# A change to a kernel

A Trainium2 kernel in raw Bass. Each change is traced through the code before it is run; then its result is given, and at the end why.

## The inputs

From the reference program:

~~~python
D_MODEL = 1024
BATCH = 1
SEQ = 512
DEPTH = 2
N_MEM = 256
D_FF = 2816
EPS = 1e-6
ROPE_THETA = 10000.0
GLA_HEADS = 4
GLA_DK = 64
GLA_DV = 128
GLA_RANK = 16
GLA_TAU = 16.0
GLA_CHUNK = 64
GLA_WIDTH = GLA_HEADS * GLA_DV
S5_GROUP = 16
S5_WIDTH = D_MODEL - GLA_WIDTH
S5_GROUPS = S5_WIDTH // S5_GROUP
S5_STATE = 64
S5_DT_MIN = 0.001
S5_DT_MAX = 0.1
ATT_HEADS = 8
ATT_KV_HEADS = 2
ATT_HEAD_DIM = D_MODEL // ATT_HEADS
IDX_HEADS = 8
IDX_DIM = 64
TOPK_MAX = 256
Q_BLOCK = 128
XA_HEADS = 4
XA_HEAD_DIM = D_MODEL // XA_HEADS
N_EVEN = (DEPTH + 1) // 2
N_ODD = DEPTH // 2
EV_SIZES = (GLA_HEADS * GLA_DK, GLA_HEADS * GLA_DK, GLA_WIDTH, GLA_WIDTH, GLA_RANK, S5_WIDTH)
OD_SIZES = (ATT_HEADS * ATT_HEAD_DIM, ATT_KV_HEADS * ATT_HEAD_DIM, ATT_KV_HEADS * ATT_HEAD_DIM,
            IDX_HEADS * IDX_DIM, IDX_DIM, IDX_HEADS)
EV_IN = sum(EV_SIZES)
OD_IN = sum(OD_SIZES)
kernel_name = "hybrid_gla_s5_dsa_macaron_memxattn"
~~~

The reference program's inputs, by name, type and shape:

~~~text
x: float32 [1, 512, 1024]
mem: float32 [1, 256, 1024]
positions: int32 [1, 512]
ffn1_norm: float32 [2, 1024]
ffn1_w_gate: float32 [2, 1024, 2816]
ffn1_w_up: float32 [2, 1024, 2816]
ffn1_w_down: float32 [2, 2816, 1024]
mix_norm: float32 [2, 1024]
ev_w_in: float32 [1, 1024, 2064]
ev_w_out: float32 [1, 1024, 1024]
gla_w_alpha: float32 [1, 16, 256]
gla_b_alpha: float32 [1, 256]
gla_norm: float32 [1, 128]
s5_lambda_re: float32 [1, 32, 64]
s5_lambda_im: float32 [1, 32, 64]
s5_log_dt: float32 [1, 32]
s5_B_re: float32 [1, 32, 64, 16]
s5_B_im: float32 [1, 32, 64, 16]
s5_C_re: float32 [1, 32, 16, 64]
s5_C_im: float32 [1, 32, 16, 64]
s5_D: float32 [1, 32, 16]
s5_w_glu: float32 [1, 512, 512]
s5_b_glu: float32 [1, 512]
od_w_in: float32 [1, 1024, 2120]
od_w_out: float32 [1, 1024, 1024]
xa_norm: float32 [2, 1024]
mem_norm: float32 [1024]
xa_wq: float32 [2, 1024, 1024]
xa_wk: float32 [2, 1024, 1024]
xa_wv: float32 [2, 1024, 1024]
xa_wo: float32 [2, 1024, 1024]
ffn2_norm: float32 [2, 1024]
ffn2_w_gate: float32 [2, 1024, 2816]
ffn2_w_up: float32 [2, 1024, 2816]
ffn2_w_down: float32 [2, 2816, 1024]
final_norm: float32 [1024]
~~~

## The kernel

This version passes the check below. Parts that the changes do not touch are left out, as marked.

~~~python
from contextlib import ExitStack
import numpy as np
import concourse.bass as bass
from concourse import mybir
F32 = mybir.dt.float32
F32R = mybir.dt.float32r
I32 = mybir.dt.int32
ALU = mybir.AluOpType
ACT = mybir.ActivationFunctionType
AX = mybir.AxisListType
P = 128
T = 512
D = 1024
KC = D // P
MEM = 256
FF = 2816
FC = FF // P
# ... lines 18 to 42 left out
FFN_AT = [0, 125, 191, 315]
# ... lines 44 to 83 left out
def kv_free(l, t):
    if l and t == 0:
        return ("idx_acc", len(LOGITS))
    if l:
        return ("kv_out", 12 + t if t < 8 else 20 + (t - 8) // 2) if t < 8 or t % 2 == 0 else None
    return ("kv_out", t - 1) if 2 <= t < 8 else KV_FREE_0.get(t)
TAP_BANKS = [1, 0, 1]
WARM = 11
# ... lines 92 to 100 stand in the diff
SECOND_BANK = 1
HALF_T = T // 2
XQ_BASE, OD_BASE = [13, 36], 21
PAIRS = FFN_AT + XQ_AT + [EV_AT, OD_AT]
_SPLITS = [("n0", 8), ("h0", FC), ("n1", 8), ("y", 4), ("glu", 4), ("gla", 4), ("n2", 8), ("xa0", 8),
           ("n3", 8), ("h1", FC), ("n4", 8), ("h2", FC), ("n5", 8), ("att", 8), ("n6", 8), ("xa1", 8),
# ... lines 107 to 113 left out
LOGITS = [(qb, hd + e) for qb, hd in ((3, 0), (2, 0), (3, 2), (2, 2), (3, 4), (2, 4), (3, 6), (2, 6),
                                      (1, 0), (1, 2), (1, 4), (1, 6)) for e in range(2)]
LOGIT_TILES = range(3, 9)
# ... lines 117 to 156 left out
A_GAINED = 14 * T
# ... lines 158 to 161 left out
SEVEN_HELD = {"S1": 4, "S2": 6, "S4": 0, "S3": 2}
def seven_of(f, p):
    return SEVEN_BEFORE[f] + p - SEVEN[f]
def seven_at(f):
    return sorted(SEVEN).index(f)
def is_seven(b):
    return any(FFN_AT[f] + 2 * at <= b < FFN_AT[f] + 2 * FC for f, at in SEVEN.items())
def sevens_before(b):
    return sum(is_seven(x) for x in range(b))
def build_trunk(nc, xT, memT, pos, vecs, w_alpha, s5b, s5bt, s5c, blocks, mats, mask, rows, stream, out):
    with ExitStack() as ctx:
# ... lines 173 to 175 left out
        def S(name):
            if name not in sems:
                sems[name] = ctx.enter_context(nc.semaphore(name))
            return sems[name]
        ps = ctx.enter_context(nc.psum_tensor("ps", [P, 8, T], F32))
# ... lines 181 to 196 left out
        ones = sb("ones", [P, P])
# ... lines 198 to 237 left out
        def gain(n, k):
            return vec[:, V_GAIN + 8 * n + k:V_GAIN + 8 * n + k + 1]
# ... lines 240 to 252 left out
        def gate_up(p):
            g, u = (ps[:, BANKS[2 * (p % 2) + e], :] for e in range(2))
            return g[:, 0:HALF_T], g[:, HALF_T:T], u[:, 0:HALF_T], u[:, HALF_T:T]
        def kept(p, name):
            return {"c1": sq[:, p % 2, 0:HALF_T], "c5": sq[:, 0, HALF_T:T], "c2": sq[:, 1, HALF_T:T]}[name]
        second = ps[:, SECOND_BANK, 0:HALF_T]
        gained = ar[:, A_GAINED:A_GAINED + KC * T].rearrange("p (k t) -> p k t", k=KC)
        def quarter_of(i, j):
            return gained[:, 4 * (j - 1):4 * j, (i - 1) * HALF_T:i * HALF_T]
        token_sum = ps[:, 6:8, :].rearrange("p b (e t) -> p (b e) t", e=2)
        def held(f, name, part):
            at = SEVEN_HELD[name]
            return X[1 - NORM_TO[FFN_NORM[f]]][:, at:at + 2, part, :].rearrange("p a (e t) -> p a e t", e=2)
        def held_chunk(f, name, part, k):
            e = k % 2
            return X[1 - NORM_TO[FFN_NORM[f]]][:, SEVEN_HELD[name] + k // 2, part, e * HALF_T:(e + 1) * HALF_T]
        block = ctx.enter_context(nc.Block())
        @block.sync
        def _(sp):
# ... lines 272 to 295 left out
            def plain(first, end):
                n = (end - first) // 2
                with sp.Fori(0, n) as i:
                    for e in range(2):
                        for half in range(2):
                            reload(i * 2 + (first + e), (first + e) % 2, half)
                for b in range(first + 2 * n, end):
                    for half in range(2):
                        reload(b, b % 2, half)
            def seven(f, p):
                g, u, n = FFN_AT[f] + 2 * p, FFN_AT[f] + 2 * p + 1, 3 * (seven_of(f, p) - 1)
                again = p > SEVEN[f]
                sp.wait_ge(S("half_split"), g - 1)
                if again:
                    sp.wait_ge(S("w_sum"), n + 1)
                load(g, g % 2, 0)
                sp.wait_ge(S("half_split"), u - 1)
                load(u, u % 2, 0)
                if again:
                    sp.wait_ge(split_ready, g - 1)
                    sp.wait_ge(S("w_sum"), n + 2)
                else:
                    sp.wait_ge(split_ready, u - 1)
                load(u, u % 2, 1)
                sp.wait_ge(split_ready, u - 1 if again else g - 1)
                if again:
                    sp.wait_ge(S("w_sum"), n + 3)
                load(g, g % 2, 1)
            first = 2
            for f in sorted(SEVEN):
                plain(first, FFN_AT[f] + 2 * SEVEN[f])
                for p in range(SEVEN[f], FC + 1):
                    seven(f, p)
                first = FFN_AT[f] + 2 * FC + 2
            plain(first, N_BLOCKS)
# ... lines 331 to 334 left out
        def _(pool):
            def split(b, half):
# ... lines 337 to 343 left out
                if b in HIGH_ON_ACT:
                    pool.wait_ge(S("act_high"), 2 * HIGH_ON_ACT.index(b) + half + 1)
# ... lines 346 to 385 left out
            def seven_product(f, p):
                pool.wait_ge(S("silu"), FC * f + p + 1)
# ... lines 388 to 390 left out
            while b < N_BLOCKS:
                if is_seven(b):
                    f = max(g for g in SEVEN if FFN_AT[g] < b)
                    for p in range(SEVEN[f], FC):
                        if p - 2 >= SEVEN[f]:
# ... lines 396 to 408 left out
        def _(pe):
# ... lines 410 to 417 left out
            def mean_square(n):
                pe.wait_ge(*((S("ones_set"), 1) if n == 0 else (S("std_ready"), n)))
                def turn_over(count):
                    for _ in range(count):
                        pe.matmul(ps[:, 2, 0:P], ones[:], ones[:], start=True, stop=True)
                if n == 0:
                    pe.wait_ge(S("sq_added"), 8)
                    pe.matmul(ps[:, SSQ_BANK, :], ones[:], tg[:, 0, :], start=True, stop=True
                              ).then_inc(S("ssq_done"), 1)
                    return
                if n == 8:
# ... lines 429 to 431 left out
                    for tt in range(4):
                        pe.matmul(ps[:, MEAN_BANK + tt, 0:1], sq[:, 0, tt * P:(tt + 1) * P], ones[:, 0:1],
                                  start=True, stop=False)
                    turn_over(2)
                    for tt in range(4):
                        pe.wait_ge(S("sq_added"), 8 * n + 7 + tt // 2)
                        m = pe.matmul(ps[:, MEAN_BANK + tt, 0:1], tg[:, 0, tt * P:(tt + 1) * P], ones[:, 0:1],
# ... lines 439 to 466 left out
            def project(n, at, nt, x, free_sem, free_base, per, waits0, waits1, between=None, beside=None):
# ... lines 468 to 470 left out
                    pe.wait_ge(s, v)
                for k in range(KC):
                    if k == KC // 2 and n:
                        pe.wait_ge(split_ready, at + 2)
                    if n == 0 and k == 0:
                        pe.wait_ge(S("x_hi"), 1)
                        for t in range(2):
                            for _ in range(3 * t):
                                pe.matmul(ps[:, 7, 0:P], ones[:], ones[:], start=True, stop=True)
                            pe.wait_ge(S("quarter"), t + 1)
                            for s in range(2):
                                pe.matmul(ps[:, BANKS[t], :], W[:, t, s, 0:P], X[x][:, 0, 0, :],
                                          start=(s == 0), stop=False)
                        pe.wait_ge(S("x_lo"), 1)
                        for t in range(2):
                            pe.matmul(ps[:, BANKS[t], :], W[:, t, 0, 0:P], X[x][:, 0, 1, :], start=False, stop=False)
                        continue
# ... lines 488 to 508 left out
                full, first = (nt - 4) // 4, 1
                if per == 2 and nt < 8:
                    for t in range(4, nt):
                        tile(at + t, ((at + t) % 2, BANKS[t % 4]), x, (free_sem, free_base + 1))
                    return
                if between is not None:
                    for t in range(4, 8):
                        free = [(S("gate_ready"), free_base + 1), (S("up_ready"), free_base + 1),
                                (free_sem, free_base + 2), (free_sem, free_base + 2)][t - 4]
# ... lines 518 to 524 stand in the diff
                            tile(i * 4 + (at + t), ((at + t) % 2, BANKS[t]), x, (free_sem, need))
                for t in range(4 + 4 * full, nt):
                    tile(at + t, ((at + t) % 2, BANKS[t % 4]), x, (free_sem, free_base + t - 3))
            def ffn(f):
                n, at = FFN_NORM[f], FFN_AT[f]
                x, xo = NORM_TO[n], 1 - NORM_TO[n]
                w0 = [(S("h_ready"), 8 * (n - 1) + (3 if f == 2 else 6))] if n else []
                w1 = [(S("h_ready"), 8 * n)] if n else []
                project(n, at, 2 * SEVEN.get(f, FC), x, S("hid_done"), FC * f, 2, w0, w1,
                        (lambda: memory_norm(f // 2)) if f % 2 == 0 else None)
                if f in SEVEN:
                    for p in range(SEVEN[f], FC):
                        seven(f, p)
                dn = at + 2 * FC
                order = DOWN_FIRST_SEVEN if f in SEVEN else DOWN_FIRST
                def down_k(slot, d4, b, nn, start, stop):
                    at = order.index(nn) if start else nn
# ... lines 542 to 545 left out
                def down(b, slot, d4, lo, first):
                    pe.wait_ge(S("half_split"), b + 1)
                    pe.wait_ge(S("x_lo"), lo)
                    for i, nn in enumerate(order if first else range(8)):
# ... lines 550 to 552 left out
                        if first and nn == 0:
                            pe.wait_ge(S("std_ready"), n + 1)
                        if first and nn == 1 and f not in SEVEN:
                            pe.wait_ge(S("hid_done"), FC * (f + 1))
                        if first and nn == 1 and f in SEVEN:
                            pe.wait_ge(S("gate_ready"), FC * (f + 1) - 1)
                        if first and nn == 7 and f in SEVEN:
                            pe.wait_ge(S("gate_ready"), FC * (f + 1))
                        m = down_k(slot, d4, b, nn, first, False)
# ... lines 562 to 565 left out
                with pe.Fori(1, 5) as i:
# ... lines 567 to 580 left out
            def seven(f, p):
                x, at = NORM_TO[FFN_NORM[f]], FFN_AT[f] + 2 * p
                q, n = seven_of(f, p), 4 * seven_at(f)
                c11, c21, c12, _ = gate_up(p)
                first = p == SEVEN[f]
                def tokens(i, j):
                    t = slice((i - 1) * HALF_T, i * HALF_T)
# ... lines 588 to 603 left out
                if first:
                    pe.wait_ge(S("s_lo"), n + 1)
                product(c12, "T1", summed("S1"), start=True).then_inc(S("m_done"), 1)
                pe.wait_ge(S("u_lo"), 3 * q + 2)
                pe.wait_ge(S("m_kept"), 3 * q + 1)
                if first:
                    pe.wait_ge(S("s_lo"), n + 2)
                product(c21, "T2", summed("S2")).then_inc(S("m_done"), 1)
                pe.wait_ge(split_ready, at + 1)
                pe.wait_ge(S("m_kept"), 3 * q + 2)
                if first:
                    pe.wait_ge(S("s_lo"), n + 3)
                product(c12, "B22", summed("S4"), stop=True).then_inc(S("half_done"), 1)
                pe.wait_ge(S("half_split"), at + 2)
                pe.wait_ge(S("m_kept"), 3 * q + 3)
                if first:
                    pe.wait_ge(S("s_lo"), n + 4)
                product(c21, "T3", summed("S3")).then_inc(S("block_done"), 1)
                pe.wait_ge(split_ready, at + 2)
                if not first:
# ... lines 624 to 652 left out
            def memory_norm(l):
                pe.wait_ge(S("msq_added"), 8 * l + 8)
                pe.matmul(ps[:, 1, 0:MEM], ones[:], std[:, MEM:T], start=True, stop=True).then_inc(S("mssq_done"), 1)
# ... lines 656 to 719 left out
            def gla():
# ... lines 721 to 766 left out
                def mean(hd):
# ... lines 768 to 772 left out
                    pe.matmul(ps[:, hd % 2, :], ones[:], sq[:, hd % 2, :], start=True, stop=True
# ... lines 774 to 903 left out
            def logit_pair(j):
                qb, first = LOGITS[2 * j]
                nk = (qb + 1) * P
                pe.wait_ge(S("rope_done"), first // 2 + 2)
                if j >= 1:
                    pe.wait_ge(S("idx_acc"), 2 * j)
                for e in range(2):
                    r = slice(64 * e, 64 * e + 64)
                    pe.matmul(ps[:, e, 0:nk], Pt[10 + first // 2][r, qb * P:(qb + 1) * P],
                              Pt[14][r, 0:nk], start=True, stop=True).then_inc(S("logit_mm"), 1)
            def odd_inputs():
                od_values()
                for u in range(OD_TILES):
                    def beside(k):
                        if u in LOGIT_TILES and k in LOGIT_CHUNKS:
                            logit_pair(2 * (u - LOGIT_TILES[0]) + LOGIT_CHUNKS.index(k))
# ... lines 920 to 925 left out
                    elif u == 1:
                        free = (S("std_ready"), 6)
                    elif u < 6:
# ... lines 929 to 933 left out
            def attention(fill):
                def scores(i):
                    g, qb = UNITS[i]
                    nk = (qb + 1) * P
                    pe.wait_ge(S("rope_done"), OD_ORDER.index(8 + g) + 1)
# ... lines 939 to 1083 left out
                pe.wait_ge(S("proj_out"), 13)
                gla_alpha()
                values(EV_V_AT, 0, T, EV_V_BANKS)
                values(EV_V_AT, 1, T, EV_V_BANKS, lambda: s5_outputs(3))
                for q in range(2, 4):
                    values(EV_V_AT, q, T, EV_V_BANKS)
            kv_at = [0]
            pe.wait_ge(S("ones_set"), 1)
            for _ in range(WARM):
                pe.matmul(ps[:, 7, 0:P], ones[:], ones[:], start=True, stop=True)
            ffn(0)
            project(1, EV_AT, 4, 1, S("proj_out"), 0, 1,
                    [(S("h_ready"), 3)], [(S("h_ready"), 8)], beside=s5_beside)
            even_inputs()
            gla()
            out_proj(0, OUT_CHUNKS, [X_LO_GLU + k + 1 for k in range(4)] + [X_LO_GLA + k + 1 for k in range(4)],
                     [(S("gla_o"), 2)], beside=lambda t: kv_tile(0, 11 + t) if t < 5 else None)
            cross(0, 2, [(S("h_ready"), 14)], [(S("h_ready"), 16)])
            out_proj(1, [(0, k) for k in range(KC)], [X_LO_XA[0] + max(k + 1, 4) for k in range(8)], [])
# ... lines 1103 to 1119 left out
        def _(act):
            step = [0]
            def chain(ins, wait=True):
                step[0] += 1
                ins.then_inc(S("act_step"), 1)
                if wait:
# ... lines 1126 to 1131 stand in the diff
                    act.wait_ge(S("ones_set"), 1)
                    act.activation(col[:, 0:1], ones[:, 0:1], ACT.Square)
                    act.wait_ge(S("vec_in"), 16)
                    for k in range(KC):
                        if k in X_PIECES:
                            act.wait_ge(S(f"x_in{k}"), 16)
                        hi(X[to][:, k, 0, :], h[:, k, :], 0, scale=gain(0, k))
                        if k < 4:
                            half, q = k // 2, k % 2
                            c = quarter(half, q)
                            act.wait_ge(S(f"{'raw' if q else 'piece'}1{'ab'[half]}"), 16)
                            act.activation(W[:, 1, 0, c], raw[:, 1, c], ACT.Copy).then_inc(S("piece_high"), 1)
# ... lines 1144 to 1149 stand in the diff
                    if between is not None:
                        between(k)
                    act.wait_ge(S("h_ready"), 8 * (n - 1) + k + 1)
                    if to is not None:
                        if n in (1, 4, 5) and k >= 4:
                            f = {1: 0, 4: 1, 5: 2}[n]
# ... lines 1156 to 1158 left out
                        hi(X[to][:, k, 0, :], h[:, k, :], 0, scale=gain(n, k))
                    act.wait_ge(S("sq_added"), 8 * n + k - 1)
                    if n == 8 and k == KC - 1:
                        for e in range(2):
                            act.wait_ge(S("h_ready"), 8 * (n - 1) + k + 1 + e)
                            c = slice(e * T // 2, (e + 1) * T // 2)
                            act.activation(sq[:, k % 2, c], h[:, k, c], ACT.Square).then_inc(S("sq_ready"), 1)
# ... lines 1166 to 1185 stand in the diff
                act.wait_ge(S("ssq_done"), n + 1)
                if n >= 1:
                    act.wait_ge(S("rstd_ready"), n)
                if n == 8:
                    act.activation(std[:, 0:4], ps[:, MEAN_BANK:MEAN_BANK + 4, 0], ACT.Sqrt, bias=epsc[:, 0:1]
                                   ).then_inc(S("std_ready"), 1)
                    act.activation(h[:, Y_POOL[1], :], h[:, Y_POOL[1], :], ACT.Copy, scale=gain(8, Y_POOL[1]))
                    act.wait_ge(S("rstd_rows"), 2)
                    act.activation(tu[:, 0, :], ps[:, Y_BANKS[1], :], ACT.Copy).then_inc(S("y_rows"), 1)
# ... lines 1195 to 1203 left out
            def ffn(f, beside=None, behind=None):
                at, xo = FFN_AT[f], 1 - NORM_TO[FFN_NORM[f]]
                def silu(i, s):
                    act.wait_ge(S("gate_ready"), i * 2 + (FC * f + s + 1))
                    act.activation(sg[:, s, :], tg[:, s, :], ACT.Silu).then_inc(S("silu"), 1)
                def table(q):
                    sl = q % 2
                    m, c, sn = kv[:, 4 * sl * T:(4 * sl + 1) * T], kv[:, (4 * sl + 2) * T:(4 * sl + 3) * T], \
                        kv[:, (4 * sl + 3) * T:(4 * sl + 4) * T]
                    act.wait_ge(S("s5_turn"), q + 1)
                    if q >= 2:
                        act.wait_ge(S(f"tab_out{sl}"), 16)
                    chain(act.activation(sn, m, ACT.Sin, scale=TWO_PI_BELOW))
                    chain(act.activation(m, m, ACT.Abs))
# ... lines 1218 to 1253 stand in the diff
                        act.wait_ge(S("block_done"), used)
                    ch = [6, 7, 4, 5][d4]
                    act.activation(X[xo][:, ch:ch + 1, 0, :], hid[:, d, :], ACT.Copy).then_inc(S("x_hi"), 1)
                if f in SEVEN:
                    act.wait_ge(S("m_done"), 3 * SEVEN_BEFORE[f + 1])
# ... lines 1259 to 1261 left out
                for s in range(1 if f in SEVEN else 0, 2):
                    silu(last, s)
# ... lines 1264 to 1266 left out
                if f == 1:
                    for d in range(4, 20):
                        part(slice(d, d + 1), d % 4, dn + d - 3)
                        if d in TABLES_BEHIND:
                            tables(TABLES_BEHIND.index(d))
                else:
                    with act.Fori(1, 5) as i:
# ... lines 1274 to 1279 left out
            def sums_high(f, names):
                for name in names:
                    i = 4 * seven_at(f) + ["S1", "S2", "S4", "S3"].index(name)
                    act.wait_ge(S("s_sum"), i + 1)
                    if name in ("S4", "S3"):
# ... lines 1285 to 1292 stand in the diff
                        act.wait_ge(*raw_sem(f, p, name))
                        src = raw_of(f, name)
                    else:
                        if name == "T3":
                            act.wait_ge(S("w_sum3"), q + 1)
                        else:
                            act.wait_ge(S("w_sum"), 3 * q + ("T1", "T2", "T4").index(name) + 1)
                        src = weight_sum(name)
                    if name in ("B11", "T1", "T2"):
                        if p > at:
                            act.wait_ge(S("m_done"), 3 * (q - 1) + ("B11", "T1", "T2").index(name) + 1)
# ... lines 1304 to 1306 left out
                    act.activation(unit(f, name, 0), src, ACT.Copy).then_inc(S("u_hi"), 1)
                def keep(p, name):
                    q, i = seven_of(f, p), ("c1", "c5", "c2").index(name)
                    c11, c21, c12, c22 = gate_up(p)
                    act.wait_ge(S("m_done"), 3 * q + i + 1)
                    before = 3 * (q - 1) + {"c2": 1, "c5": 2, "c1": 0}[name]
# ... lines 1313 to 1325 stand in the diff
                for name in ("T3", "B21"):
                    high(at, name)
                for p in range(at, FC):
                    high(p, "T4")
                    if p > at:
                        silu((p - 1) // 2, (p - 1) % 2)
# ... lines 1332 to 1340 left out
            def memory_squares(l):
                m = area(A_MEM, 4 * T).rearrange("p (k m) -> p k m", m=MEM)
                act.wait_ge(S(f"mem_in{l}"), 16)
                for k in range(KC):
                    if k >= 2:
                        act.wait_ge(S("msq_added"), 8 * l + k - 1)
                    act.activation(sq[:, k % 2, 0:MEM], m[:, k, :], ACT.Square).then_inc(S("msq_ready"), 1)
            def memory(l):
                act.wait_ge(S("mssq_done"), l + 1)
                act.wait_ge(S("rstd_ready"), [1, 5][l])
                act.activation(std[:, 0:MEM], ps[:, 1, 0:MEM], ACT.Sqrt, bias=epsc[:, 0:1]
                               ).then_inc(S("mstd"), 1)
            def memory_split(l):
# ... lines 1354 to 1356 left out
                for k in range(KC):
                    act.activation(memX[:, k, 0, :], m[:, k, :], ACT.Copy).then_inc(S("mem_hi"), 1)
            def kv_out(l, t):
                act.wait_ge(S("block_done"), kv_block(l, t) + 1)
                if t < 8:
                    act.activation(KT[:, t, :], ps[:, kv_bank(l, t), 0:MEM], ACT.Copy
                                   ).then_inc(S("kv_out"), 1)
                elif t % 2 == 1:
                    quarter = (t - 8) // 2
                    act.activation(VM[:, :, quarter * MEM:(quarter + 1) * MEM],
                                   ps[:, kv_bank(l, t), :].rearrange("p (m d) -> p m d", m=2), ACT.Copy
                                   ).then_inc(S("kv_out"), 1)
            def gla_log():
# ... lines 1370 to 1378 left out
                chain(act.activation(g, g, ACT.Exp, scale=-1.0))
                act.activation(g, g, ACT.Ln, bias=1.0).then_inc(S("g_ln"), 1)
            def gla_decay():
                for p in range(2):
# ... lines 1383 to 1386 left out
                    act.activation(tg[:, p, :], bc, ACT.Exp, scale=1.0 / GLA_TAU).then_inc(S("g_eb"), 1)
                    act.activation(area(A_KINV + p * T), bc, ACT.Exp, scale=-1.0 / GLA_TAU).then_inc(S("g_einv"), 1)
                    act.activation(col[:, p * 8:p * 8 + 8], bc.rearrange("p (c i) -> p c i", i=64)[:, :, 63],
                                   ACT.Exp, scale=1.0 / GLA_TAU).then_inc(S("g_decay"), 1)
                for p in range(2):
                    act.wait_ge(S("g_rel"), p + 1)
                    act.activation(tu[:, p, :], tu[:, p, :], ACT.Exp, scale=-1.0 / GLA_TAU).then_inc(S("g_eend"), 1)
            def gla():
# ... lines 1395 to 1401 left out
                def root(hd):
# ... lines 1403 to 1405 left out
                    act.activation(std[:], ps[:, hd % 2, :], ACT.Sqrt, bias=epsc[:, 0:1], scale=float(KC)
# ... lines 1407 to 1409 left out
                for p in range(2):
                    act.activation(kend_t[:, :, p, :], ps[:, 6 + p, :].rearrange("p (t f) -> p t f", t=4), ACT.Copy
# ... lines 1412 to 1436 left out
            def weights_high(b):
                s = b % 2
                for half in range(2):
# ... lines 1440 to 1442 left out
                    act.activation(W[:, s, 0, c], raw[:, s, c], ACT.Copy).then_inc(S("act_high"), 1)
# ... lines 1444 to 1446 left out
            def s5_constants():
                act.wait_ge(S("th_ready"), 1)
                act.activation(tiny[:, 6, :], tiny[:, 5, :], ACT.Abs).then_inc(S("th_abs"), 1)
                act.activation(tiny[:, 8, :], tiny[:, 5, :], ACT.Sin).then_inc(S("th_trig"), 1)
                act.wait_ge(S("th_abs"), 1)
                act.activation(tiny[:, 7, :], tiny[:, 6, :], ACT.Sin, scale=-1.0, bias=epsc[:, 1:2]
                               ).then_inc(S("th_trig"), 1)
# ... lines 1454 to 1467 left out
            def s5_weights():
                for i in range(3):
                    act.wait_ge(S("s5_tr"), i + 1)
                    for c in range(2):
                        act.activation(b_in(i, c), ps[:, 6 + c, :], ACT.Copy).then_inc(S("s5_w"), 1)
# ... lines 1473 to 1476 left out
            def s5():
# ... lines 1478 to 1492 left out
                for tt in range(4):
                    act.activation(val[:, tt, :], ps[:, EV_V_BANKS[tt], :], ACT.Copy,
                                   scale=col[:, 16 + tt:17 + tt]).then_inc(S("gla_v"), 1)
# ... lines 1496 to 1506 left out
            def tables(i):
# ... lines 1508 to 1511 left out
                act.activation(c, c, ACT.Sin, scale=-1.0, bias=epsc[:, 1:2]).then_inc(S("tab"), 1)
            def swap(u):
# ... lines 1514 to 1520 left out
                for at in range(0, P, 2 * n):
                    for lo, up in ((at, at + n), (at + n, at)):
                        m = act.activation(ps[lo:lo + n, 6 + i % 2, :], ps[up:up + n, b, :], ACT.Copy)
                m.then_inc(S("rope_s"), 1)
            def odd_inputs():
# ... lines 1526 to 1530 left out
                for u in range(OD_TILES):
# ... lines 1532 to 1537 left out
                    if u == 0:
                        act.wait_ge(S("rcol_ready"), 2)
                        for tt in range(4):
                            act.wait_ge(S("wi_ready"), tt + 1)
                            act.activation(od_val[:, tt, :], ps[:, BANKS[tt], 0:2 * P],
                                           ACT.Copy, scale=col[:, 16 + tt:17 + tt]).then_inc(S("od_v"), 1)
            def attention(fill):
# ... lines 1545 to 1554 left out
                def normalise(i):
# ... lines 1556 to 1558 left out
                    for j in range(4):
                        m = act.activation(pr[j], pr[j], ACT.Copy, scale=col[:, c + 12 + j:c + 13 + j])
                    m.then_inc(S("att_p"), 1)
                def copy(i, kc):
# ... lines 1563 to 1566 left out
                    act.activation(area(A_PT + kc * T), ps[:, 6 + nt % 2, :], ACT.Copy).then_inc(S("att_t"), 1)
# ... lines 1568 to 1592 left out
            def cross(l):
                def exps(hd):
                    pb, c = A_XP + (hd % 2) * 2 * T, 16 * (hd % 2)
                    act.wait_ge(S("xa_nm"), 4 * l + hd + 1)
                    for qb in range(QB):
                        e = act.activation(area(pb + qb * MEM, MEM),
                                           ps[:, XS_BANKS[hd % 2] + qb // 2, (qb % 2) * MEM:(qb % 2 + 1) * MEM],
                                           ACT.Exp, scale=XA_DIM ** -0.5, bias=col[:, c + 4 + qb:c + 5 + qb],
                                           accum_out=col[:, c + 8 + qb:c + 9 + qb])
                    e.then_inc(S("xa_p"), 1)
                def copies(hd):
                    for mc in range(2):
                        act.wait_ge(S("xa_tr"), 8 * l + 2 * hd + mc + 1)
                        act.activation(split_p(hd, mc, 0), ps[:, BANKS[2 + mc], :], ACT.Copy).then_inc(S("xa_t"), 1)
                def value(hd):
                    if hd == 2:
                        act.wait_ge(S("block_done"), XQ_AT[l] + 8)
                    act.activation(split_v(hd, 0), value_of(hd), ACT.Copy).then_inc(S("xv_hi"), 1)
# ... lines 1611 to 1672 left out
        def _(dve):
# ... lines 1674 to 1681 left out
            def norm(n, factor, mm_sem, mm_base, banks):
                to = NORM_TO[n] if n < 8 else None
                def lower(k):
# ... lines 1685 to 1687 left out
                    dve.scalar_tensor_tensor(X[to][:, k, 1, :], h[:, k, :], gain(n, k),
# ... lines 1689 to 1707 left out
                else:
                    for k in range(KC):
                        if mm_sem is not None and k < 7:
                            dve.wait_ge(mm_sem, mm_base[0] + k + 1)
                        elif mm_sem is not None:
# ... lines 1713 to 1731 left out
                            add_square(k - 1)
                    if n < 8:
                        lower(KC - 1)
                        add_square(KC - 1)
                if 0 < n < 8:
# ... lines 1737 to 1749 stand in the diff
                    return
                dve.reciprocal(rstd[:], std[:]).then_inc(S("rstd_ready"), 1)
                dve.wait_ge(S("rstd_ready"), n + 1)
            def token_add(f, name):
                n = seven_at(f)
                i = ["S1", "S2", "S4", "S3"].index(name)
                dve.wait_ge(S("gained"), 13 * n + (13 if name == "S3" else 12))
                if name in ("S2", "S4"):
                    dve.wait_ge(S("s_lo"), 4 * n + i)
                left, right = {"S1": (token_sum, quarter_of(2, 1)), "S2": (token_sum, quarter_of(1, 1)),
# ... lines 1760 to 1765 stand in the diff
                                  held(f, name, 0).bitcast(F32), ALU.subtract).then_inc(S("s_lo"), 1)
            def norm_after_ffn(n, f):
                norm(n, 0.5, S("down_out"), (7 * f, FFN_AT[f] + FFN_BLOCKS), DOWN_BANKS)
            def norm_after_out(n, o):
                norm(n, 1.0, None, (None, o), [BANKS[t % 4] for t in range(8)])
            def ffn(f, beside=None, behind=None):
                at, xo = FFN_AT[f], 1 - NORM_TO[FFN_NORM[f]]
                def gate(i, s):
                    dve.wait_ge(S("block_done"), i * 4 + (at + 2 * s + 1))
                    dve.tensor_tensor(tg[:, s, :], ps[:, BANKS[2 * s], :], rstd[:], ALU.mult
                                      ).then_inc(S("gate_ready"), 1)
                    dve.wait_ge(S("block_done"), i * 4 + (at + 2 * s + 2))
                    dve.tensor_tensor(tu[:, s, :], ps[:, BANKS[2 * s + 1], :], rstd[:], ALU.mult
                                      ).then_inc(S("up_ready"), 1)
                    dve.wait_ge(S("up_ready"), i * 2 + (FC * f + s + 1))
                    dve.wait_ge(S("silu"), i * 2 + (FC * f + s + 1))
                    j = i * 2 + s
                    dst = hid[:, j:j + 1, :] if isinstance(i, int) else hid[:, bass.ds(j, 1), :]
                    dve.tensor_tensor(dst, sg[:, s:s + 1, :], tu[:, s:s + 1, :], ALU.mult
                                      ).then_inc(S("hid_done"), 1)
                def part(d, d4, count):
                    ch = [6, 7, 4, 5][d4]
                    dve.wait_ge(S("x_hi"), count)
                    dve.tensor_tensor(X[xo][:, ch:ch + 1, 1, :], hid[:, d, :],
                                      X[xo][:, ch:ch + 1, 0, :].bitcast(F32), ALU.subtract
                                      ).then_inc(S("x_lo"), 1)
# ... lines 1792 to 1826 stand in the diff
                    for d in range(4):
                        low_part(d)
                    for s in range(2):
                        gate(last, s)
                dve.wait_ge(S("hid_done"), FC * (f + 1))
                if beside is not None:
                    beside()
                if f == 0:
                    steps = s5_all_weights()
                    for d in range(4, 20):
                        part(slice(d, d + 1), d % 4, base + d + 1)
                        if 5 <= d < 19:
                            next(steps)
                elif f == 1:
                    for d in range(4, 20):
                        low_part(d)
                        if d in TABLES_BEHIND:
                            tables(TABLES_BEHIND.index(d))
                else:
                    with dve.Fori(1, 5) as i:
# ... lines 1847 to 1852 left out
            def seven(f, gate, low_part):
                at = SEVEN[f]
                def add(p, name):
# ... lines 1856 to 1865 left out
                    elif name == "T2":
# ... lines 1867 to 1880 left out
                def join(p, name):
# ... lines 1882 to 1887 left out
                    elif name == "C22":
# ... lines 1889 to 1897 left out
                    dve.wait_ge(S("hid_done"), FC * f + p - 1)
                    dve.tensor_tensor(tu[:, s, :], ps[:, BANKS[2 * s + 1], :], rstd[:], ALU.mult
                                      ).then_inc(S("up_ready"), 1)
                def gate_out(p):
                    s = p % 2
# ... lines 1903 to 1914 stand in the diff
                add(at, "T4")
                low(at, "T2")
                gate((at - 1) // 2, (at - 1) % 2)
                for p in range(at, FC):
                    more = p + 1 < FC
# ... lines 1920 to 1935 left out
                    if not more:
                        dve.wait_ge(S("hid_done"), FC * f + 4)
                        low_part(0)
                        low_part(1)
                join(FC - 1, "C11")
                last, s = FC - 1, (FC - 1) % 2
                gate_out(last)
                dve.wait_ge(S("up_ready"), FC * (f + 1))
                dve.wait_ge(S("silu"), FC * (f + 1))
                dve.tensor_tensor(hid[:, last, :], sg[:, s, :], tu[:, s, :], ALU.mult).then_inc(S("hid_done"), 1)
                low_part(2)
                low_part(3)
# ... lines 1948 to 1965 left out
            def memory_sum(l):
                so_far = ps[:, 1, MEM:T]
                for k in range(KC):
                    dve.wait_ge(S("msq_ready"), 8 * l + k + 1)
                    if k == 0:
                        ins = dve.tensor_copy(so_far, sq[:, 0, 0:MEM])
                    else:
                        dve.wait_ge(S("msq_added"), 8 * l + k)
                        ins = dve.tensor_tensor(std[:, MEM:T] if k == KC - 1 else so_far, so_far,
                                                sq[:, k % 2, 0:MEM], ALU.add)
                    ins.then_inc(S("msq_added"), 1)
            def memory(l):
                m = area(A_MEM, 4 * T).rearrange("p (k m) -> p k m", m=MEM)
                dve.wait_ge(S("mstd"), l + 1)
                chain(dve.reciprocal(std[:, MEM:T], std[:, 0:MEM]))
                for k in range(KC):
                    g = vec[:, V_MEMG + k:V_MEMG + k + 1]
                    dve.scalar_tensor_tensor(m[:, k, :], m[:, k, :], g, std[:, MEM:T], ALU.mult, ALU.mult
                                             ).then_inc(S("mem_n"), 1)
                dve.wait_ge(S("mem_n"), 8 * l + 8)
# ... lines 1986 to 2008 left out
            def s5_constants():
# ... lines 2010 to 2067 left out
            def turns(q):
                if q == 0:
                    dve.wait_ge(S("time_in"), 16)
                time = area(A_TIME).rearrange("p (j k) -> p j k", j=4)
                ph = sc5[:, C_PH + 4 * q:C_PH + 4 * q + 4].unsqueeze(2).to_broadcast([P, 4, NK])
                pl = sc5[:, C_PL + 4 * q:C_PL + 4 * q + 4].unsqueeze(2).to_broadcast([P, 4, NK])
                a, b = (kv[:, (4 * (q % 2) + i) * T:(4 * (q % 2) + i + 1) * T].rearrange("p (j k) -> p j k", j=4)
                        for i in range(2))
                chain(dve.tensor_tensor(a, time, ph, ALU.mult))
                chain(dve.tensor_scalar(b, a, MAGIC, MAGIC, ALU.add, ALU.subtract))
                chain(dve.tensor_tensor(a, a, b, ALU.subtract))
                chain(dve.tensor_tensor(b, time, pl, ALU.mult))
                chain(dve.tensor_tensor(a, a, b, ALU.add))
                chain(dve.tensor_scalar(b, a, MAGIC, MAGIC, ALU.add, ALU.subtract))
                dve.tensor_tensor(a, a, b, ALU.subtract).then_inc(S("s5_turn"), 1)
# ... lines 2083 to 2340 left out
            def odd_inputs():
# ... lines 2342 to 2344 left out
                for u in range(OD_TILES):
                    first = 4 * (u + 1 - LOGIT_TILES[0])
                    if u + 1 in LOGIT_TILES:
                        add_logit(first)
                        add_logit(first + 1)
                    def later_pair():
                        add_logit(first + 2)
                        add_logit(first + 3)
# ... lines 2353 to 2359 left out
                    elif 8 <= u < 14:
# ... lines 2361 to 2460 left out
            dve.memset(ones[:], 1.0 / D).then_inc(S("ones_set"), 1)
            dve.wait_ge(S("ones_set"), 1)
            dve.tensor_copy(ones_r[:], ones[:]).then_inc(S("ones_set"), 1)
# ... lines 2464 to 2498 left out
            for k in range(KC - len(Y_POOL)):
                dve.scalar_tensor_tensor(h[:, k, :], h[:, k, :], gain(8, k), ps[:, Y_BANKS[0], :], ALU.mult, ALU.mult
# ... lines 2501 to 2507 left out
def lay_out(inp):
# ... lines 2509 to 2519 left out
    def ffn(name, l):
        gate, up = wide(a[f"{name}_w_gate"][l]), wide(a[f"{name}_w_up"][l])
        add(np.stack([gate, up], axis=1).reshape(2 * FC, P, KC, P))
        down = rows_of(a[f"{name}_w_down"][l], 1).reshape(FC, P, 8, P)
        down[0] = down[0][:, DOWN_FIRST_SEVEN if 2 * l + (name == "ffn2") in SEVEN else DOWN_FIRST]
        add(down)
    def memory(l):
        wv = a["xa_wv"][l]
        return list(wide(a["xa_wk"][l])) + [
            b for quarter in range(4) for b in rows_of(wv[:, quarter * MEM:(quarter + 1) * MEM], 4)]
# ... lines 2530 to 2536 left out
    region = {f"{kind}{t}": b for kind, each in (("k", memory(0)), ("g", glu), ("o", outs)) for t, b in enumerate(each)}
# ... lines 2538 to 2551 left out
    for b in memory(1):
# ... lines 2553 to 2604 left out
~~~

## The check

Each version is built for the chip and then run in the instruction-level simulator with its race detector on. The run must end, and the outputs must be finite and agree with the reference within bounds. A version can fail by a data race, a semaphore race, a deadlock, NaN or inf, wrong values, a read of memory that it has not written, or a refusal by the build. The simulator fills memory that was never written with NaN and refuses most reads of bytes that still belong to an earlier tile.

## Change 1, to the kernel above

~~~diff
--- before.py
+++ after.py
@@ -92,9 +92,9 @@
 X_PIECES = [0, 1, 2, 3, 4, 6]
 NORM_TO = [0, 1, 1, 1, 0, 1, 1, 1]
 FFN_NORM = [0, 3, 4, 7]
-CONSTANTS_AT, TABLES_AT = [0, 2, 3, 4, 5], 6
+CONSTANTS_AT, TABLES_AT = [1, 2, 3, 5, 6], 7
 OUT_NORM = [2, 3, 6, 7]
-SEVEN = {1: 3, 3: 3}
+SEVEN = {0: 12, 1: 3, 2: 6, 3: 3}
 TABLES_BEHIND = (10, 16)
 SEVEN_BEFORE = {f: sum(FC - at for g, at in SEVEN.items() if g < f) for f in range(5)}
 SUM_BANKS = {"T1": 6, "T2": 7, "T4": 0}
@@ -518,7 +518,7 @@
                         tile(at + t, ((at + t) % 2, BANKS[t % 4]), x, free)
                     between()
                     first = 2
-                if full >= 1:
+                if full >= first:
                     with pe.Fori(first, 1 + full) as i:
                         for t in range(4):
                             need = (i * 2 + (t // 2 - 1) if per == 2 else i * 4 + (t - 3)) + free_base
@@ -1126,6 +1126,15 @@
                     act.wait_ge(S("act_step"), step[0])
             def hi(dst, src, count, **kw):
                 act.activation(dst, src, ACT.Copy, **kw).then_inc(S("x_hi"), 1)
+            def token_operands(n, k):
+                if k < 4:
+                    act.activation(gained[:, k, :], h[:, k, :], ACT.Copy, scale=gain(n, k)).then_inc(S("gained"), 1)
+                else:
+                    act.activation(gained[:, k, 0:HALF_T], h[:, k, 0:HALF_T], ACT.Copy, scale=gain(n, k)
+                                   ).then_inc(S("gained"), 1)
+                for c in {4: [] if n == 4 else [4], 5: [4, 5] if n == 4 else [5]}.get(k, [k] if k > 5 else []):
+                    act.activation(token_sum[:, c - 4, :], h[:, c, HALF_T:T], ACT.Copy, scale=gain(n, c)
+                                   ).then_inc(S("gained"), 1)
             def norm(n, between=None):
                 to = NORM_TO[n] if n < 8 else None
                 if n == 0:
@@ -1144,6 +1153,8 @@
                     for k in range(KC):
                         act.activation(area(k * T) if k else ps[:, SSQ_BANK, :], h[:, k, :], ACT.Square
                                        ).then_inc(S("sq_ready"), 1)
+                    for k in range(KC):
+                        token_operands(0, k)
                 if n == 8:
                     act.activation(tiny[:, 0, 0:1], epsc[:, 0:1], ACT.Sqrt)
                 for k in range(KC if n else 0):
@@ -1166,20 +1177,13 @@
                         continue
                     act.activation(sq[:, k % 2, :], h[:, k, :], ACT.Square).then_inc(S("sq_ready"), 1)
                     if n in FFN_NORM and FFN_NORM.index(n) in SEVEN:
-                        if k < 4:
-                            act.activation(gained[:, k, :], h[:, k, :], ACT.Copy, scale=gain(n, k)
-                                           ).then_inc(S("gained"), 1)
-                        else:
-                            act.activation(token_sum[:, k - 4, :], h[:, k, HALF_T:T], ACT.Copy, scale=gain(n, k)
-                                           ).then_inc(S("gained"), 1)
-                            act.activation(gained[:, k, 0:HALF_T], h[:, k, 0:HALF_T], ACT.Copy, scale=gain(n, k)
-                                           ).then_inc(S("gained"), 1)
+                        token_operands(n, k)
                 if n == 0:
                     act.wait_ge(S("eps_set"), 2)
                 if 0 < n < 8:
                     act.wait_ge(S("sq_added"), 8 * n + 8)
                     act.activation(X[1 - to][:, 0, 0, :], ps[:, SSQ_BANK, :], ACT.Copy).then_inc(S("ssq_hi"), 1)
-                if n in FFN_NORM and FFN_NORM.index(n) in SEVEN:
+                if n and n in FFN_NORM and FFN_NORM.index(n) in SEVEN:
                     sums_high(FFN_NORM.index(n), ("S1", "S2"))
                 if n == 8:
                     act.activation(h[:, Y_POOL[0], :], h[:, Y_POOL[0], :], ACT.Copy, scale=gain(8, Y_POOL[0]))
@@ -1218,36 +1222,10 @@
                     chain(act.activation(c, m, ACT.Sin, scale=-TWO_PI_BELOW, bias=epsc[:, 1:2]))
                     act.dma_start(s5_tables[q], kv[:, (4 * sl + 2) * T:(4 * sl + 4) * T]).then_inc(S(f"tab_out{sl}"), 16)
                 last = FC // 2 - 1
-                if f in SEVEN:
-                    seven(f, silu)
-                elif f == 0:
+                if f == 0:
                     act.dma_start(area(A_CRAW, 2 * T), s5c.rearrange("p c j o -> p (c j o)")).then_inc(S("s5c_in"), 16)
                     act.dma_start(area(A_BRAW, 2 * T), s5bt.rearrange("p c j o -> p (c j o)")).then_inc(S("b_raw"), 16)
-                    for i in range(last):
-                        for s in range(2):
-                            silu(i, s)
-                        if i == 0:
-                            memory_squares(0)
-                        if i == 1:
-                            memory(0)
-                        if i == CONSTANTS_AT[2]:
-                            s5_constants()
-                        if i >= TABLES_AT:
-                            table(i - TABLES_AT)
-                elif f == 2:
-                    for i in range(2):
-                        for s in range(2):
-                            silu(i, s)
-                        if i == 0:
-                            memory_squares(1)
-                    memory(1)
-                    with act.Fori(2, last) as i:
-                        for s in range(2):
-                            silu(i, s)
-                else:
-                    with act.Fori(0, last) as i:
-                        for s in range(2):
-                            silu(i, s)
+                seven(f, silu, table)
                 dn = at + 2 * FC
                 def part(d, d4, used):
                     if used is not None:
@@ -1285,8 +1263,17 @@
                         act.wait_ge(S("ssq_done"), FFN_NORM[f] + 1)
                     act.activation(held(f, name, 0), token_sum.rearrange("p (a e) t -> p a e t", e=2), ACT.Copy
                                    ).then_inc(S("s_hi"), 1)
-            def seven(f, silu):
+            def seven(f, silu, table):
                 at = SEVEN[f]
+                def aside(p):
+                    if f in (0, 2) and p == 1:
+                        memory_squares(f // 2)
+                    if f in (0, 2) and p == 3:
+                        memory(f // 2)
+                    if f == 0 and p == CONSTANTS_AT[2] + 1:
+                        s5_constants()
+                    if f == 0 and TABLES_AT <= p < TABLES_AT + 4:
+                        table(p - TABLES_AT)
                 def high(p, name):
                     q, b = seven_of(f, p), FFN_AT[f] + 2 * p
                     if name in ("B11", "B22", "B21"):
@@ -1313,13 +1300,18 @@
                     if before > 0:
                         act.wait_ge(S("m_joined"), before)
                     act.activation(kept(p, name), c12 if name == "c5" else c21, ACT.Copy).then_inc(S("m_kept"), 1)
-                sums_high(f, ("S4",))
-                silu(0, 0)
+                if f == 0:
+                    silu(0, 0)
+                    sums_high(f, ("S1", "S2", "S4"))
+                else:
+                    sums_high(f, ("S4",))
+                    silu(0, 0)
                 act.wait_ge(S("s_lo"), 4 * seven_at(f) + 3)
                 act.activation(token_sum, quarter_of(1, 1), ACT.Copy).then_inc(S("gained"), 1)
                 sums_high(f, ("S3",))
                 for p in range(1, at - 1):
                     silu(p // 2, p % 2)
+                    aside(p)
                 for name in ("B11", "T1", "T2", "B22"):
                     high(at, name)
                 silu((at - 1) // 2, (at - 1) % 2)
@@ -1737,13 +1729,8 @@
                     dve.wait_ge(S("ssq_hi"), n)
                     dve.tensor_tensor(X[1 - to][:, 0, 1, :], ps[:, SSQ_BANK, :], X[1 - to][:, 0, 0, :].bitcast(F32),
                                       ALU.subtract).then_inc(S("ssq_lo"), 1)
-                if n in FFN_NORM and FFN_NORM.index(n) in SEVEN:
-                    f = FFN_NORM.index(n)
-                    token_add(f, "S1")
-                    token_low(f, "S1")
-                    token_add(f, "S2")
-                    token_low(f, "S2")
-                    token_add(f, "S4")
+                if n and n in FFN_NORM and FFN_NORM.index(n) in SEVEN:
+                    first_sums(FFN_NORM.index(n))
                 dve.wait_ge(S("std_ready"), n + 1)
                 if n == 8:
                     dve.reciprocal(col[:, 0:4], std[:, 0:4]).then_inc(S("rstd_ready"), 1)
@@ -1760,6 +1747,12 @@
                                "S4": (quarter_of(1, 2), token_sum), "S3": (token_sum, quarter_of(2, 1))}[name]
                 dve.tensor_tensor(token_sum, left, right, ALU.add if name == "S1" else ALU.subtract
                                   ).then_inc(S("s_sum"), 1)
+            def first_sums(f):
+                token_add(f, "S1")
+                token_low(f, "S1")
+                token_add(f, "S2")
+                token_low(f, "S2")
+                token_add(f, "S4")
             def token_low(f, name):
                 dve.wait_ge(S("s_hi"), 4 * seven_at(f) + ["S1", "S2", "S4", "S3"].index(name) + 1)
                 dve.tensor_tensor(held(f, name, 1), token_sum.rearrange("p (a e) t -> p a e t", e=2),
@@ -1792,35 +1785,7 @@
                 def low_part(d):
                     part(slice(d, d + 1), d % 4, X_LO_HID[f] + d + 1)
                 last = FC // 2 - 1
-                if f in SEVEN:
-                    seven(f, gate, low_part)
-                elif f == 0:
-                    parts = s5_constants()
-                    for i in range(last):
-                        for s in range(2):
-                            gate(i, s)
-                        if i == 0:
-                            memory_sum(0)
-                        if i == 1:
-                            memory(0)
-                        if i in CONSTANTS_AT:
-                            next(parts)
-                        if i >= TABLES_AT:
-                            turns(i - TABLES_AT)
-                elif f == 2:
-                    for i in range(2):
-                        for s in range(2):
-                            gate(i, s)
-                        if i == 0:
-                            memory_sum(1)
-                    memory(1)
-                    with dve.Fori(2, last) as i:
-                        for s in range(2):
-                            gate(i, s)
-                else:
-                    with dve.Fori(0, last) as i:
-                        for s in range(2):
-                            gate(i, s)
+                seven(f, gate, low_part)
                 base = X_LO_HID[f]
                 if f not in SEVEN:
                     dve.wait_ge(S("hid_done"), FC * f + 4)
@@ -1903,12 +1868,26 @@
                     dve.wait_ge(S("m_joined"), 3 * seven_of(f, p) + 3)
                     dve.tensor_tensor(tg[:, s, :], ps[:, BANKS[2 * s], :], rstd[:], ALU.mult
                                       ).then_inc(S("gate_ready"), 1)
+                parts = s5_constants()
+                def aside(p):
+                    if f in (0, 2) and p == 1:
+                        memory_sum(f // 2)
+                    if f == 0 and p in CONSTANTS_AT:
+                        next(parts)
+                    if f in (0, 2) and p == (3 if f else 4):
+                        memory(f // 2)
+                    if f == 0 and TABLES_AT <= p < TABLES_AT + 4:
+                        turns(p - TABLES_AT)
                 gate(0, 0)
+                if f == 0:
+                    first_sums(f)
                 token_low(f, "S4")
                 token_add(f, "S3")
                 for p in range(1, at - 1):
                     gate(p // 2, p % 2)
-                token_low(f, "S3")
+                    if p == 1:
+                        token_low(f, "S3")
+                    aside(p)
                 add(at, "T1")
                 add(at, "T2")
                 low(at, "T1")
~~~

### Trace

1. The diff, hunk by hunk.
- `CONSTANTS_AT`, `TABLES_AT` move to per-pair counts, and `SEVEN` becomes `{0: 12, 1: 3, 2: 6, 3: 3}`.
- `project`: the loop guard becomes `full >= first`.
- ACT gains `token_operands(n, k)`, writing `gained` (SBUF, from 14*T) and `token_sum` (PSUM banks 6 and 7), semaphore `gained`.
- ACT norm 0 calls it for all k; other norms call it in place of the inline copies; `sums_high` S1, S2 in the norm only for n > 0.
- ACT `ffn` always calls `seven(f, silu, table)`; memory, constants and tables move into `aside(p)`; f = 0 does S1, S2, S4 after `silu(0, 0)`.
- DVE: `first_sums` is factored out, called in the norm for n > 0 and after `gate(0, 0)` for f = 0; `aside(p)` gets the side work; `token_low(f, "S3")` moves into p = 1.

2. Block ranges. `is_seven` now also gives 24..43 for f = 0 and 203..234 for f = 2. SP: `plain(2, 24)`, pairs 12..22, `first = 46`; `plain(46, 131)`; `first = 171`; `plain(171, 203)`; `first = 237`; `plain(237, 321)`. Each seven loop ends with p = 22, the two blocks after the pairs, so no block is skipped. On Pool, `FFN_AT[g] < b` gives g = 0 at b = 24. This closes.

3. PE loop bounds. For f = 0, `nt = 24`, `full = 5`, `first = 2`: trips 2..5 cover tiles 8..23, and the tail from 24 is empty. For f = 2, `nt = 12`, `full = 2`: trip 2 covers tiles 8..11. At i = 2, t = 0, `need` is 4 - 1 + base = base + 3, pair 2 finished, which held tile 4's bank. Correct.

4. Does the `gained` count still reach 12? k = 0..3 give 4 and k = 4..7 give 4 more. The second loop gives chunks 4, 5, 6, 7 once each: at n = 4, k = 4 gives none and k = 5 gives two. The total is 12; the quarter copy makes 13. `token_add` waits for `13 * n + 12` or 13, with n = `seven_at(f)` = f now. The counts agree.

5. Does the S chain of f = 0 deadlock? DVE `gate(0, 0)` waits `silu` 1, which ACT does before any sum. DVE S1 gives `s_sum` 1, ACT `s_hi` 1, DVE `s_lo` 1, then S2 likewise, then `s_sum` 3. ACT S4 waits `ssq_done` 1, and mean_square(0) increments it. `s_hi` 3 lets DVE give `s_lo` 3; ACT copies the quarter (`gained` 13); DVE adds S3; ACT gives `s_hi` 4, then `silu(0, 1)`. DVE `gate(0, 1)` precedes the low S3 and needs only that silu. There is no cycle.

6. Side work of f = 0. `range(1, at - 1)` is p = 1..10. DVE: memory_sum at 1, parts at 1, 2, 3, 5, 6, memory at 4, turns at 7..10. ACT: squares at 1, memory at 3, constants at 4, tables at 7..10. ACT memory at p = 3 waits `mssq_done` 1; PE reaches `memory_norm` after tile 7, needing hid_done up to 2 and `msq_added` 8, which DVE supplies at p = 1. `mstd` then serves DVE at p = 4. ACT's constants wait `th_ready`; the old schedule obtained it from the first three parts before the next silu, and the third part now precedes DVE's gate 4. Five parts and four tables match the old numbers. For f = 2, p runs 1..4, so both memory steps occur. This closes for the printed waits; the bodies of the parts and the addresses of `A_MEM`, `A_CRAW`, `A_BRAW` and `A_TIME` beside `gained` are left out.

7. Table slots: `turns(2)` at p = 9 rewrites slot 0's first half. It follows gate 9, which waits `silu` 10, issued by ACT after `table(0)` and its chained Sin. The DMA reads only the slot's other half. Closed.

8. The new accesses to banks 6 and 7 in norm 0. `token_sum = ps[:, 6:8, :]` splits each bank in two, so index 2 (chunk 6) is bank 7, columns 0..255, and index 3 is bank 7, columns 256..511. Who else uses bank 7 at the start? PE does, twice:
 - `for _ in range(WARM): pe.matmul(ps[:, 7, 0:P], ones[:], ones[:], ...)`, 11 matmuls after `ones_set` 1;
 - in `project`, n == 0, k == 0, t == 1: `for _ in range(3 * t): pe.matmul(ps[:, 7, 0:P], ones[:], ones[:], ...)`, 3 matmuls after `pe.wait_ge(S("x_hi"), 1)` and `quarter` 1.
 Columns 0..127 of bank 7 are the same bytes as part of `token_sum[:, 2, :]`. None of these matmuls carries an increment.

9. Is ACT held behind them? ACT's path in norm 0 is printed whole: `ones_set` 1, `vec_in` 16, `x_in{k}` 16, the `piece`/`raw` DMA semaphores, eight `hi` calls, eight squares, then `token_operands(0, k)`. None of those waits names a PE semaphore. `ones_set` comes from DVE and the rest are input DMAs. The first PE results, `ssq_done` 1 and the `block_done` counts, are waited for only later: `act.wait_ge(S("ssq_done"), n + 1)` stands after the new loop, and `gate_ready` later still.

10. Could an indirect order exist? PE waits for ACT through `x_hi` 1, after ACT's first split, so the three filler matmuls follow that split; but ACT goes on to all remaining work without hearing back. `quarter` also points towards PE. The only ACT waits that could carry a PE order are the input loads, and a later `x_in` load would have to be issued by a queue that waited for these filler matmuls, which have no semaphore. The matmul that follows them needs `quarter` 2, and its tile completes only at the end of the k loop, which needs `x_lo` and so ACT's splits of all chunks. No printed edge brings it back ahead of the token copies.

11. Consequence. The ACT write of `token_sum[:, 2, :]` and the PE write of `ps[:, 7, 0:P]` hit the same bytes with no order. The Trainium skill's page "PSUM — Partial Sum Buffer" says that TensorE and ScalarE on one bank and quadrant together collide, with writes mostly dropped, and asks for a semaphore by bank. Even where the fillers usually finish early, that is timing only. If one came late, the token sums would hold filler values.

12. Why did the earlier version not meet this? Its first ffn was not in `SEVEN`, so norm 0 wrote no `token_sum`, and ACT reached norm 3 long after PE results it had waited for. `turn_over` uses bank 2, which does not overlap.

13. DVE's first read, `token_add(0, "S1")`, follows `block_done` 1 and `gained` 12, so it is ordered behind both. The unordered pair is only the two writes. Norm 4's chunk 4 is delayed to k = 5 because of bank 6; the bank order of `DOWN_BANKS` is left out, so that place is not judged.

14. Weighing. Loop bounds, counts and the S chain close. The surviving fault is the unsynchronised write of bank 7 by PE's filler matmuls against ACT's new copies in norm 0. It is met at the very start, before any result could differ, and it exists on every schedule as a missing order. The forecast is that the race detector reports a data race in PSUM bank 7.

Verdict before the run: it fails with a data race (chance of passing: 13 in 100).

### Result

The version failed with a data race.

~~~text
PsumBankConflict: PSUM bank conflict (core 0): Activation WRITE(ps) and the earlier PE WRITE(ps) both use PSUM bank 7, partitions 0-31, and nothing orders them: the earlier instruction is PE instruction #16 and engine Activation is only synchronized with PE instructions through #0.
Prior Instruction I-4449 :  PE Matmult out=[dt.float32@ps_set+3584:[[4096, 128], [1, 128]]] in=[dt.float32@ones_set:[[128, 128], [1, 128]], dt.float32@ones_set:[[128, 128], [1, 128]]] start_tensor_calc=True stop_tensor_calc=True tile_size=(128, 128) tile_position=(0, 0) 
Current Instruction I-17275 : ACT Activation out=[dt.float32@ps_set+3584:[[4096, 128], [1, 256]]] in=[dt.float32@h_set+3328:[[4096, 128], [1, 256]], 0, dt.float32@vec_set+6:[[143, 128], [1, 1]], 0] func=ActivationFunctionType.Copy  update:S[gained]++1
~~~

## Trying a fix

Steps 8 to 11 already found this fault. Offset 3584 is 7 * 512, and the input offset 3328 is 6 * 512 + 256: chunk 6 into `token_sum[:, 2, :]`. PE is ordered only through #0. Moving both fillers to banks that PE alone uses then removes the sharing.

~~~diff
--- before.py
+++ after.py
@@ -477,5 +477,5 @@
                         for t in range(2):
                             for _ in range(3 * t):
-                                pe.matmul(ps[:, 7, 0:P], ones[:], ones[:], start=True, stop=True)
+                                pe.matmul(ps[:, BANKS[t], 0:P], ones[:], ones[:], start=True, stop=True)
                             pe.wait_ge(S("quarter"), t + 1)
                             for s in range(2):
@@ -1091,5 +1091,5 @@
             pe.wait_ge(S("ones_set"), 1)
             for _ in range(WARM):
-                pe.matmul(ps[:, 7, 0:P], ones[:], ones[:], start=True, stop=True)
+                pe.matmul(ps[:, BANKS[0], 0:P], ones[:], ones[:], start=True, stop=True)
             ffn(0)
             project(1, EV_AT, 4, 1, S("proj_out"), 0, 1,
~~~

The fillers now write `BANKS[0]` and `BANKS[1]` before the first products there, whose `start=True` overwrites them; the printed gate readers wait for `block_done`. No semaphore or count changes, so no new cycle arises. The remaining risk is a second fault that the early stop hid, such as `gained` overlapping left-out areas, or the moved side work of the first and third ffn. Chance of passing: 66 in 100.

The patched version passed the check.

The run confirms that the message is gone and no second fault showed; the patched version was not run on a chip. The patch cures the fault without a new wait, and the change stays whole. "banks that PE alone uses" is false: DVE's `gate` reads `BANKS[0]` and `BANKS[1]` after `block_done`. The values of `BANKS` are left out, so the choice rested partly on unseen lines. Neither hunk was tested alone.

## Why change 1 failed

The rule behind the message: accesses of two engines to the same 32-partition quadrant of one bank need an order between them, reads and writes alike. Before change 1, norm 0 had no token copies, and that protected the same filler lines. The page "PSUM — Partial Sum Buffer" says that an actual overlap raises `PSUM_COLLISION` and mostly drops the ScalarE write, so a result on the chip could be wrong when timing brings them together (not run).

The trace in hindsight. The forecast was right. Steps 8 to 10 decided it: the `token_sum` index arithmetic, and the list of ACT waits that name no PE semaphore.

Step 13 is false in "The unordered pair is only the two writes": chunk 7 goes to `token_sum[:, 3, :]`, bank 7 columns 256 to 511, so that copy too was unordered with the warm-up and filler matmuls by bank.

Step 13's reason for delaying chunk 4 at norm 4, "because of bank 6", rests on the left-out `DOWN_BANKS`. Step 5's "needs only that silu" leaves out that `gate(0, 1)` also waits for `block_done` 3 and 4 from PE; the patched run met no deadlock there. Step 6 left the area addresses open, and the pass of the patched version shows no simulator fault there.

To carry over. When a change makes an engine read or write a PSUM bank earlier in the kernel, look for throwaway warm-up or filler matmuls in the same bank and quadrant, and check that some wait orders them with the new access. Where they carry no increment, a wait on a later PE result before the access gives that order.
